# A change to a kernel

A Trainium2 kernel in Tile. Each change is traced through the code before it is run; then its result is given, and at the end why.

## The inputs

From the reference program:

~~~python
D_MODEL = 1024
BATCH = 1
SEQ = 128
DEPTH = 2
DEC_BATCH = 1
DEC_SEQ = 1024
PAST_LEN = 128
GRID_W = 64
N_EVEN = (DEPTH + 1) // 2
N_ODD = DEPTH // 2
EPS = 1e-6
HEAD_DIM = 64
A_Q_HEADS = 8
A_KV_HEADS = 2
A_GROUPS = A_Q_HEADS // A_KV_HEADS
WINDOW = 128
BLOCK = 128
ROPE_BASE = 10000.0
NEG_INF = -1e30
B_HEADS = 4
B_DK = 64
B_DV = 128
GLA_RANK = 16
GLA_NORMALIZER = 16.0
GLA_CHUNK = 64
A_WIDTH = A_Q_HEADS * HEAD_DIM
B_WIDTH = B_HEADS * B_DV
MIX_WIDTH = A_WIDTH + B_WIDTH
SIZES_EVEN = (A_Q_HEADS * HEAD_DIM, A_KV_HEADS * HEAD_DIM, A_KV_HEADS * HEAD_DIM,
              B_HEADS * B_DK, B_HEADS * B_DK, B_HEADS * B_DV, B_HEADS * B_DV, 2 * GLA_RANK)
P_EVEN = sum(SIZES_EVEN)
D_RNN = D_MODEL
LRU_BLOCK_W = 256
LRU_BLOCKS = D_RNN // LRU_BLOCK_W
CONV_W = 4
LRU_C = 8.0
D_FF = ((8 * D_MODEL + 3 * 256 - 1) // (3 * 256)) * 256
kernel_name = 'hybrid_diffusion_prefix_step'
~~~

The reference program's inputs, by name, type and shape:

~~~text
x_prompt: float32 [1, 128, 1024]
x_sample: float32 [1, 1024, 1024]
c: float32 [1, 1024]
cache_k: float32 [1, 1, 128, 2, 64]
cache_v: float32 [1, 1, 128, 2, 64]
state_gla: float32 [1, 1, 2, 4, 64, 128]
state_lru: float32 [1, 1, 2, 1024]
c_ctx: float32 [1024]
w_ada: float32 [2, 1024, 6144]
b_ada: float32 [2, 6144]
norm_mix: float32 [2, 1024]
norm_ffn: float32 [2, 1024]
w_in_even: float32 [1, 1024, 2336]
attn_sink: float32 [1, 8]
w_alpha: float32 [1, 2, 16, 256]
b_alpha: float32 [1, 2, 256]
gla_gain: float32 [1, 512]
w_out_even: float32 [1, 1024, 1024]
w_in_odd: float32 [1, 1024, 2048]
conv_w: float32 [1, 4, 1024]
conv_b: float32 [1, 1024]
w_gate_a: float32 [1, 2, 4, 256, 256]
b_gate_a: float32 [1, 2, 1024]
w_gate_x: float32 [1, 2, 4, 256, 256]
b_gate_x: float32 [1, 2, 1024]
lru_lambda: float32 [1, 2, 1024]
w_out_odd: float32 [1, 1024, 1024]
w_ffn_in: float32 [2, 1024, 5632]
w_ffn_out: float32 [2, 2816, 1024]
norm_final: float32 [1024]
~~~

## The kernel

This version passes the check below. Parts that the changes do not touch are left out, as marked.

~~~python
import contextlib
import functools
import numpy as np
import concourse.bass as bass
from concourse import mybir
F32 = mybir.dt.float32
F32R = mybir.dt.float32r
BF16 = mybir.dt.bfloat16
U8 = mybir.dt.uint8
AF = mybir.ActivationFunctionType
ALU = mybir.AluOpType
D = 1024
TC = 128
TL = 1024
T = TC + TL
CW = 384
NCH = T // CW
SB = T // 2
HW = SB // 2
HQ = HW // 2
U = T
NU = 34
DFF = 2816
NFF = DFF // 128
EPS = 1e-6
C_BADA = 0
C_NMIX = 96
C_NFFN = 112
C_NFIN = 128
C_CONVW = 136
C_CONVB = 168
C_BGA = 176
C_BGX = 192
C_LAM = 208
C_H0 = 224
C_GAIN = 240
C_BALPHA = 244
C_SINK = 248
NCOL = 256
def body(tc, A):
    nc = tc.nc
    ve, sc, pe, gp, sy = nc.vector, nc.scalar, nc.tensor, nc.gpsimd, nc.sync
    def f_(ap):
        return ap.bitcast(F32)
    with contextlib.ExitStack() as ctx:
        st = ctx.enter_context(tc.tile_pool(name="st", bufs=1))
        pu = ctx.enter_context(tc.tile_pool(name="pu", bufs=1))
        pw = ctx.enter_context(tc.tile_pool(name="pw", bufs=2))
        pt = ctx.enter_context(tc.tile_pool(name="pt", bufs=5))
        pm = ctx.enter_context(tc.tile_pool(name="pm", bufs=4, space=bass.MemoryType.PSUM))
        dr = ctx.enter_context(tc.tile_pool(name="dr", bufs=1, space=bass.MemoryType.DRAM))
        cols = st.tile([128, NCOL], F32, name="cols")
        mods = st.tile([128, 192], F32, name="mods")
        scp = st.tile([128, 8, 32], F32, name="scp")
        sel = st.tile([128, 32], F32, name="sel")
        ones = st.tile([128, 128], F32, name="ones")
        ident = st.tile([128, 128], F32, name="ident")
        epst = st.tile([128, 1], F32, name="epst")
        sct = st.tile([128, 8, 2], F32, name="sct")
        small = st.tile([128, 128], F32, name="small")
        stl = st.tile([128, 16], F32, name="stl")
        mq = st.tile([128, 2, 128], U8, name="mq")
        dls = st.tile([128, 36], F32, name="dls")
        dls0 = st.tile([128, 36], F32, name="dls0")
        pair = {}
        def up(i, dt=F32):
            pair[i] = pu.tile([128, 2 * U], dt, tag=f"u{i}", name=f"u{i}", bufs=1)
            return pair[i]
        def us(i, dt=F32):
            if i in (0, 32):
                return up(i, dt)[:, :U]
            if i in (1, 33):
                return pair[i - 1][:, U:]
            return pu.tile([128, U], dt, tag=f"u{i}", name=f"u{i}", bufs=1)
        def tmp(n=CW):
            t = pt.tile([128, CW], F32, name="t")
            return t[:, :n]
        wide = [0, 8]
        def mmps():
            if wide[0]:
                wide[0] = wide[0] % 8 + 1
                if wide[0] > 3 and wide[0] <= wide[1]:
                    return aux(*(("X", 2), ("X", 2), ("S", 2), ("S", 2), ("O", 1))[wide[0] - 4])
                if wide[0] > wide[1]:
                    wide[0] = 1
            return pm.tile([128, 512], F32, name="mm", bufs=3)
        def tmpa(n=CW):
            t = pt.tile([128, CW], F32, name="ta", bufs=3)
            return t[:, :n]
        def aux(tag="S", bufs=2):
            return pm.tile([128, 512], F32, name=tag, bufs=bufs)
        def uc(i, dt=F32):
            return pu.tile([128, D], dt, tag=f"c{i}", name=f"c{i}", bufs=1)
        wext = []
        wpos = [0]
        def wtile():
            if wext:
                wpos[0] = (wpos[0] + 1) % (4 + len(wext))
                if wpos[0] >= 4:
                    i = wext[wpos[0] - 4]
                    return uc(i - 100, F32R) if i >= 100 else us(i, F32R)[:, :D]
            return pw.tile([128, D], F32R, name="w", bufs=4)
        wcopy = [sc.copy]
        def wload(ap, n=D, slots=None, he=None):
            raw = pw.tile([128, D], F32, name="raw", bufs=3)
            sy.dma_start(out=raw[:, :n], in_=ap)
            if slots:
                hi, lo = us(slots[0], F32R), us(slots[1], F32R)
            else:
                hi, lo = wtile(), wtile()
            (he or wcopy[0])(hi[:, :n], raw[:, :n])
            gp.tensor_tensor(out=lo[:, :n], in0=raw[:, :n], in1=f_(hi[:, :n]), op=ALU.subtract)
            return hi, lo
        def split(hi, lo, src, e=None):
            sc.copy(hi, src)
            return (e or ve).tensor_tensor(out=lo, in0=src, in1=f_(hi), op=ALU.subtract)
        def mm3(ps, wh, wl, hh, hl, first, last):
            pe.matmul(ps, wh, hh, start=first, stop=False)
            pe.matmul(ps, wh, hl, start=False, stop=False)
            pe.matmul(ps, wl, hh, start=False, stop=last)
        def segs(a, w):
            return [(0, 128, 0), (128, w, 1)] if a == 0 else [(0, w, 1)]
        def mod(l, j, cond, k, n=1):
            i = ((l * 6 + j) * 2 + cond) * 8 + k
            return mods[:, i:i + n]
        def ch(c):
            return slice(c * CW, (c + 1) * CW)
        sy.dma_start(out=sct, in_=A["cvecT"])
        sy.dma_start(out=cols, in_=A["cols"])
        sy.dma_start(out=ident, in_=A["ident"])
        ve.memset(ones, 1.0)
        ve.memset(epst, EPS)
        sc.activation(out=sct, in_=sct, func=AF.Silu)
        X = [us(16 + k) for k in range(8)]
        def load_x(c):
            for k in range(8):
                sy.dma_start(out=X[k][:, ch(c)], in_=A["xT"][k, :, ch(c)])
        load_x(0)
        ve.memset(scp, 0.0)
        ve.tensor_copy(scp[:, :, 0:2], sct)
        ve.tensor_reduce(sel, ident.rearrange("p (g c) -> p c g", g=4), axis=mybir.AxisListType.X, op=ALU.add)
        def ada_unit(l, u, raws=None, tag="mm"):
            ps = aux(tag, 3 if tag == "mm" else 2)
            for p in range(4):
                raw = raws[p] if raws else uc(aring[0] % 2)
                aring[0] += 1
                raw = raw[:, :D]
                sy.dma_start(out=raw, in_=A["w_ada"][l, u, p])
                for i in range(2):
                    k = 2 * p + i
                    g = k % 4
                    pe.matmul(ps[32 * g:32 * g + 32, :], scp[:, k], raw[:, i * 512:(i + 1) * 512], start=k < 4, stop=k >= 4)
            th = [tmp(256), tmp(256)]
            for i in range(2):
                sc.copy(th[i], ps[:, i * 256:(i + 1) * 256])
            ps2 = ps[:, 0:8]
            for c in range(4):
                pe.matmul(ps2[:, 2 * c:2 * c + 2], th[c // 2][:, c % 2 * 128:(c % 2 + 1) * 128], sel[:, 0:2],
                          start=True, stop=True)
            j, k0 = u // 2, (u % 2) * 4
            m = mods[:, (l * 6 + j) * 16:(l * 6 + j + 1) * 16].rearrange("p (c k) -> p c k", c=2)[:, :, k0:k0 + 4]
            b = C_BADA + l * 48 + j * 8 + k0
            ve.tensor_tensor(out=m, in0=ps2.rearrange("p (k c) -> p c k", c=2),
                             in1=cols[:, None, b:b + 4].to_broadcast([128, 2, 4]), op=ALU.add)
            if j in (1, 4):
                n0 = (C_NMIX if j == 1 else C_NFFN) + l * 8 + k0
                ve.scalar_tensor_tensor(m, m, 1.0, cols[:, None, n0:n0 + 4].to_broadcast([128, 2, 4]),
                                        op0=ALU.add, op1=ALU.mult)
        aring = [0]
        def ada_all():
            for l in range(2):
                for u in range(12):
                    if l or u >= 4:
                        yield ada_unit(l, u)
        adaq = ada_all()
        def ada_step(n=1):
            for _ in range(n):
                next(adaq, None)
        def rstd_r(sq, n, tag, w=CW, keep="r"):
            ps = aux(tag) if tag else mmps()
            m = w // 3
            for b in range(3):
                pe.matmul(ps[0:m, CW + b:CW + b + 1], sq[:, b * m:(b + 1) * m], ones[:, 0:1], start=True, stop=True)
            r = pt.tile([128, 4], F32, name=keep, bufs=3)[0:m, :3]
            sc.activation(out=r, in_=ps[0:m, CW:CW + 3], func=AF.Sqrt, scale=1.0 / n, bias=epst[0:m, 0:1])
            ve.reciprocal(r, r)
            return r, ps
        def rstd_b(r, ps, w=CW):
            m = w // 3
            for b in range(3):
                pe.matmul(ps[:, b * m:(b + 1) * m], r[:, b:b + 1].to_broadcast([m, 128]), ident[0:m, 0:m],
                          start=True, stop=True)
            return ps[:, :w]
        def sumsq(X, a, w, out=None):
# ... lines 195 to 206 left out
        def rstd_of(X, a, w=CW):
            r, ps = rstd_r(sumsq(X, a, w), D, "S", w)
            sd = tmp(w)
            sc.copy(sd, rstd_b(r, ps, w))
            return sd
        def norm_k(l, which, X, H, c, k, rs, inplace=False):
            jsh = 0 if which == 0 else 3
            a = c * CW
            xn = X[k][:, ch(c)] if inplace else tmp()
            ins = gp.tensor_tensor(out=xn, in0=X[k][:, ch(c)], in1=rs, op=ALU.mult)
            h = tmp()
            for s0, s1, cond in segs(a, CW):
                aa, sh = mod(l, jsh + 1, cond, k), mod(l, jsh, cond, k)
                sc.activation(out=H[0][k][:, a + s0:a + s1], in_=xn[:, s0:s1], func=AF.Identity, scale=aa, bias=sh)
                ve.tensor_scalar(h[:, s0:s1], xn[:, s0:s1], aa, sh, op0=ALU.mult, op1=ALU.add)
            ve.tensor_tensor(out=H[1][k][:, ch(c)], in0=h, in1=f_(H[0][k][:, ch(c)]), op=ALU.subtract)
            return ins
        def norm(l, which, X, H, c, inplace=False, rs=None):
            if rs is None:
                rs = rstd_of(X, c * CW)
            for k in range(8):
                ins = norm_k(l, which, X, H, c, k, rs, inplace)
            return ins
        def hslots(s):
            return [us(i, F32R) for i in s[:8]], [us(i, F32R) for i in s[8:]]
        def projc(w, H, evict, c):
            hi, lo = w
            ps = mmps()
            for k in range(8):
                s = slice(k * 128, (k + 1) * 128)
                mm3(ps[:, :CW], hi[:, s], lo[:, s], H[0][k][:, ch(c)], H[1][k][:, ch(c)], k == 0, k == 7)
            evict(c, ps[:, :CW])
        def proj(w, H, evict):
            for c in range(NCH):
                projc(w, H, evict, c)
        def proj2(ws, H, evicts):
            for c in range(NCH):
                for w, ev in zip(ws, evicts):
                    projc(w, H, ev, c)
        def resid(l, j, X, n, a, w, ps, alt=False):
            for s0, s1, cond in segs(a, w):
                x = X[n][:, a + s0:a + s1]
                if alt:
                    y = tmpa(s1 - s0)
                    sc.mul(y, ps[:, s0:s1], mod(l, j, cond, n))
                    gp.tensor_tensor(out=x, in0=x, in1=y, op=ALU.add)
                else:
                    ve.scalar_tensor_tensor(x, ps[:, s0:s1], mod(l, j, cond, n), x, op0=ALU.mult, op1=ALU.add)
        def outproj(wmain, nk, nper, mix, l, j, X, spans, pst=None):
            for n0 in range(0, 8, nper):
                hi, lo = wload(wmain[n0 // nper], nper * nk * 128)
                for n in range(n0, n0 + nper):
                    for a, w, o in spans:
                        ps = (pst or mmps)()
                        for i in range(nk):
                            s = slice(((n - n0) * nk + i) * 128, ((n - n0) * nk + i + 1) * 128)
                            mm3(ps[:, :w], hi[:, s], lo[:, s], mix[i][0][:, o:o + w], mix[i][1][:, o:o + w],
                                i == 0, i == nk - 1)
                        resid(l, j, X, n, a, w, ps)
        def outlast(ws, ms, l, j, X, spans, after, pst=None):
# ... lines 267 to 278 left out
        CHS = [(c * CW, CW, c * CW) for c in range(NCH)]
        HCHS = [(h * HW, HW, h * HW) for h in range(4)]
        queue = []
        def spread(r, o):
            sc.copy(o, rstd_b(r, mmps(), HW))
            return o
        def operands(l, X, sb, tslots, stg, rs):
            T, S = [], {}
# ... lines 287 to 301 left out
            def step(kt):
# ... lines 303 to 308 left out
                o = slice(kt * HW, (kt + 1) * HW)
                def put(i, src):
                    sc.copy(T[i][0][:, o], src)
                    (gp if i in (0, 4, 5) else ve).tensor_tensor(out=T[i][1][:, o], in0=src, in1=f_(T[i][0][:, o]),
                                                                 op=ALU.subtract)
# ... lines 314 to 325 left out
            def after(a, w):
                if a < SB:
                    acc[a] = sumsq(X, a, w)
            def rstd(a):
                r[a] = rstd_r(acc[a], D, None, HW, "rh")[0]
            def first():
                rstd(HW)
                t, _, step = operands(l, X, 0, tslots, stg, [spread(r[a], tmp(HW)) for a in (0, HW)])
                T.append(t)
                queue.extend(functools.partial(step, kt) for kt in range(1, 4))
                step(0)
            queue.extend([lambda: None] * 3 + [functools.partial(rstd, 0)] + [lambda: None] * 1 + [first])
            return T, after
        def ffn(l, X, T, tslots, stg, mslots, ext, bg, mid, after, finish=None):
            G = 3
            M = {}
            def fin(f, T):
# ... lines 343 to 345 left out
                for u in (f, NFF + f):
                    r = pw.tile([128, D], F32, name="raw", bufs=3)
# ... lines 348 to 368 left out
                def wp(t, i):
                    return [x[:, i * 512:(i + 1) * 512] for x in t]
                P = ((wp((ah, al), 0), 0), (wp((ah, al), 1), 4), (wp((s12h, s12l), 1), 1), (wp((s12h, s12l), 0), 2),
                     (wp((s34h, s34l), 0), 3), (wp((s34h, s34l), 1), 5), ((a2[:, :512], a2[:, 512:]), 6))
                def mms(ps, j, kt):
                    (wh, wl), i = P[j]
                    s, t = slice(kt * 128, (kt + 1) * 128), slice(kt * HW, (kt + 1) * HW)
                    mm3(ps, wh[:, s], wl[:, s], T[i][0][:, t], T[i][1][:, t], kt == 0, kt == 3)
# ... lines 377 to 383 left out
                def add(o, x, j):
                    if j in pss:
                        ps = pss[j]
                    else:
                        ps = mmps()[:, :HW]
                        for kt in range(4):
                            mms(ps, j, kt)
                    if x is None:
                        sc.copy(o, ps)
                    else:
                        ve.tensor_tensor(out=o, in0=x, in1=ps, op=ALU.add)
                    return ps
# ... lines 396 to 444 left out
        d_vb = dr.tile([9, 128, 512], F32, name="d_vb")
        d_qa = dr.tile([4, 128, T], F32, name="d_qa")
        d_b = dr.tile([4, 128, T], F32, name="d_b")
        d_qk = dr.tile([4, 128, T], F32, name="d_qk")
        d_r = dr.tile([4, 128, T], F32, name="d_r")
        d_oa = dr.tile([4, 128, T], F32, name="d_oa")
        d_x = dr.tile([8, 128, T], F32, name="d_x")
        d_y = dr.tile([8, 128, T], F32, name="d_y")
        land = [None, None]
        def etm_land(q):
            land[q] = us(32 + q)
            sy.dma_start(out=land[q][:, :1088], in_=A["w_etm"][0, q])
        for u, s0 in ((0, 8), (2, 12)):
            ada_unit(0, u, [us(s0 + p) for p in range(4)], "X")
        rs = rstd_of(X, 0)
        etm_land(0)
        for u, ss in ((1, (4, 5, 6, 7)), (3, (28, 29, 30, 31))):
            ada_unit(0, u, [us(i) for i in ss], "X")
        etm_land(1)
        H = [[None] * 8, [None] * 8]
        for k in range(8):
            H[0][k], H[1][k] = us(k, F32R), us(8 + k, F32R)
            norm_k(0, 0, X, H, 0, k, rs, inplace=True)
        W = [[[us(24 + (hf * 2 + q) * 2 + part, F32R) for part in range(2)] for q in range(2)] for hf in range(2)]
        for hf in range(2):
            if hf == 1:
                load_x(1)
            for q in range(2):
                wh, wl = W[hf][q]
                for i, s in enumerate((slice(0, 544), slice(544, 1088))):
                    if hf == 0:
                        raw = land[q][:, s]
                    else:
                        raw = pw.tile([128, D], F32, name="raw", bufs=3)[:, :544]
# ... lines 479 to 483 left out
        for blk in range(9):
# ... lines 485 to 503 left out
        for b0, b1 in ((0, 4), (4, 8), (8, 9)):
# ... lines 505 to 509 left out
        RM = us(23)
# ... lines 511 to 515 left out
        sy.dma_start(out=walp, in_=A["w_alp"])
# ... lines 517 to 530 left out
        for hd in range(4):
            gla_pre(hd)
        COS, SIN = us(16), us(17)
        sy.dma_start(out=COS[:, :TL], in_=A["rope"][0])
        sy.dma_start(out=SIN[:, :TL], in_=A["rope"][1])
        def rope(t):
            x = t[:, TC:T]
            r = us(19)[:, :TL]
            ve.stream_shuffle(r, x, [(i + 16) % 32 for i in range(32)])
            ve.tensor_tensor(out=x, in0=x, in1=COS[:, :TL], op=ALU.mult)
            gp.tensor_tensor(out=r, in0=r, in1=SIN[:, :TL], op=ALU.mult)
            ve.tensor_tensor(out=x, in0=x, in1=r, op=ALU.add)
        def ev_to(t):
            def ev(c, ps):
                sc.copy(t[:, ch(c)], ps)
            return ev
        KA, VST = us(18), us(20)
        proj(wload(A["w_ef"][4]), H, ev_to(KA))
        sy.dma_start(out=A["o_ck"], in_=KA[:, :TC])
        rope(KA)
        proj(wload(A["w_ef"][5]), H, ev_to(VST))
        sy.dma_start(out=A["o_cv"], in_=VST[:, :TC])
        KK = [[us(24 + g * 2 + part, F32R) for part in range(2)] for g in range(2)]
        VA = [us(28, F32R), us(29, F32R)]
        SM = us(30, F32R)
        cst = tmpa(256)
        sy.dma_start(out=cst[:, 0:128], in_=A["cache_v"])
        sy.dma_start(out=cst[:, 128:256], in_=A["cache_k"])
        split(SM[:, 0:128], SM[:, 128:256], cst[:, 0:128])
        def va(part, blk):
            if blk == 9:
                return SM[:, part * 128:part * 128 + 128]
            return VA[part][:, blk * 128:(blk + 1) * 128]
        def kkc(g, part):
            o = 256 + (g * 2 + part) * 128
            return SM[:, o:o + 128]
        for b0, b1 in ((0, 4), (4, 8), (8, 9)):
            ps = aux()
            n = (b1 - b0) * 128
            for b in range(b0, b1):
                pe.transpose(ps[:, (b - b0) * 128:(b - b0 + 1) * 128], VST[:, b * 128:(b + 1) * 128], ident)
            split(VA[0][:, b0 * 128:b1 * 128], VA[1][:, b0 * 128:b1 * 128], ps[:, :n])
        def kstack(src, dst_hi, dst_lo, g):
            p = slice(g * 64, g * 64 + 64)
            for q in range(2):
                sc.copy(dst_hi[q * 64:q * 64 + 64], src[p])
            for q in range(2):
                ve.tensor_tensor(out=dst_lo[q * 64:q * 64 + 64], in0=src[p], in1=f_(dst_hi[p]), op=ALU.subtract)
        for g in range(2):
            kstack(KA[:, TC:T], KK[g][0][:, 0:TL], KK[g][1][:, 0:TL], g)
# ... lines 581 to 587 left out
        nsink = small[:, 0:8]
# ... lines 589 to 591 left out
        sy.dma_start(out=amask, in_=A["amask"])
        qblk = {}
        def attention(b):
# ... lines 595 to 615 left out
            else:
                left, right = b > 0, b < 7
                nk = 2 + left + right
                mk = amask[:, 128 if left else 256:640] if right else amask[:, 0:384]
                k0 = (b - 1 if left else b) * 128
                wo, co = (0, 256) if right else (128, 0)
            w = nk * 128
            for g in range(2):
                i0 = 16 + ((b + 1) % 2) * 48 + g * 24
                mx, ssum, es, negm, den = (small[:, i0 + 4 * n:i0 + 4 * n + 4] for n in range(5))
                PU = [us(18 + 2 * g + n) for n in range(2)]
                P = [PU[i // 2][:, (i % 2) * 512:(i % 2) * 512 + w] for i in range(4)]
                for i in range(4):
                    h = 4 * g + i
                    ps = aux()
                    for part in range(2):
                        fl = dict(start=part == 0, stop=part == 1)
                        kk = KK[g][part]
                        if b < 0:
                            pe.matmul(ps[:, 0:128], qs[:, h], kkc(g, part), **fl)
                        else:
                            pe.matmul(ps[:, wo:wo + 256], qs[:, h], kk[:, k0:k0 + 256], **fl)
                    for part in range(2):
# ... lines 639 to 645 left out
                        elif b >= 0:
                            pe.matmul(ps[:, co:co + 128], qs[:, h], kk[:, TL:U], **fl)
                    if b < 0:
                        ve.tensor_reduce(mx[:, i:i + 1], ps[:, 0:w], axis=mybir.AxisListType.X, op=ALU.max)
                        src = ps[:, 0:w]
                    else:
                        ve.tensor_tensor_reduce(P[i], ps[:, 0:w], mk, 1.0, -3.0e38, ALU.add, ALU.max,
                                                accum_out=mx[:, i:i + 1])
                        src = P[i]
                    ve.scalar_tensor_tensor(negm[:, i:i + 1], mx[:, i:i + 1], -0.125, nsink[:, h:h + 1],
                                            op0=ALU.mult, op1=ALU.min)
                    sc.activation(out=P[i], in_=src, func=AF.Exp, scale=0.125, bias=negm[:, i:i + 1],
                                  accum_out=ssum[:, i:i + 1])
                ve.tensor_tensor(out=es, in0=sink[:, 4 * g:4 * g + 4], in1=negm, op=ALU.add)
                sc.activation(out=es, in_=es, func=AF.Exp)
                ve.tensor_tensor(out=den, in0=ssum, in1=es, op=ALU.add)
                ve.reciprocal(den, den)
                for i in range(4):
                    ve.tensor_scalar(P[i], P[i], den[:, i:i + 1], None, op0=ALU.mult)
                po = aux("O", 1)
                for kb in range(nk):
                    px = aux("X", 2)
                    for i in range(4):
                        pe.transpose(px[:, i * 128:(i + 1) * 128], P[i][:, kb * 128:(kb + 1) * 128], ident)
                    t = us(((11, 14) if b == 7 else (22, 32))[ptr[0] % 2], F32R)
                    ptr[0] += 1
                    ph, pl = t[:, 0:512], t[:, 512:1024]
                    split(ph, pl, px)
                    if b < 0:
                        vb = 0
                    elif kb == (nk - 1 if right else 0):
                        vb = 9
                    else:
                        vb = 1 + k0 // 128 + kb - (0 if right else 1)
                    pe.matmul(po, va(0, vb), ph, start=kb == 0, stop=False)
                    pe.matmul(po, va(0, vb), pl, start=False, stop=False)
                    pe.matmul(po, va(1, vb), ph, start=False, stop=kb == nk - 1)
                pv = po.rearrange("p (i t) -> p i t", i=4)
                ost = tmpa(256).rearrange("p (j t) -> p j t", j=2)
                for p in range(2):
                    sc.copy(ost[p * 64:p * 64 + 64], pv[g * 64:g * 64 + 64, p:4:2])
                sy.dma_start(out=d_oa[2 * g:2 * g + 2, :, a:a + 128].rearrange("j p t -> p j t"), in_=ost)
        ptr = [0]
        def ev_spill(dst, by):
            def ev(c, ps):
                t = tmp()
                if c != 1:
                    sc.mul(t, ps, by)
                else:
                    ve.tensor_scalar(t, ps, by, None, op0=ALU.mult)
                sy.dma_start(out=dst[:, ch(c)], in_=t)
            return ev
        GRP = ((0, 4), (4, 8), (8, 9))
        SETS = ((2, 8, 3, 4, 9, 15, 11, 0), (5, 8, 6, 7, 9, 10, 14, 32))
        G = {}
        atr = [0]
        def gla_init():
            mqf = tmpa(256)
            sy.dma_start(out=mqf, in_=A["gmask"])
            ve.tensor_copy(mq.rearrange("p a b -> p (a b)"), mqf)
            G["AT"] = [us(12), us(13)]
            for t in G["AT"]:
                gp.memset(t[:, :1024], 0.0)
        def gla_a(hd):
# ... lines 710 to 749 left out
            sini = pt.tile([128, CW], F32, name="ta", bufs=3)
# ... lines 751 to 753 left out
            KV = up(spr)
# ... lines 755 to 778 left out
        def gla_b(hd):
            qt, kt, vb3, KV, d0, sb = G[hd]
            F, Bk = slice(0, 64), slice(64, 128)
            D0 = us(sb)
            sc.copy(D0.rearrange("p (v c) -> p v c", c=18), d0[:, None, :].to_broadcast([128, 64, 18]))
            for vh in range(2):
                kv = KV[:, vh * U:(vh + 1) * U]
                ve.tensor_tensor_scan(kv[F], D0[F], kv[F], 0.0, op0=ALU.mult, op1=ALU.add)
                ve.tensor_tensor_scan(kv[Bk, ::-1], D0[Bk, ::-1], kv[Bk, ::-1], 0.0, op0=ALU.mult, op1=ALU.add)
            G[hd] = (qt, kt, vb3, KV.rearrange("p (v c) -> p v c", c=18))
        def gla_c(hd):
            qt, kt, vb3, s3 = G[hd]
            def S(c):
                return s3[:, :, c]
            o32 = G[hd] = us(SETS[hd % 2][6])
            for b0, b1 in ((0, 4), (4, 8), (8, 9)):
                nb = b1 - b0
                t = G["AT"][atr[0] % 2]
                atr[0] += 1
                af, ab = t[:, 0:512], t[:, 512:1024]
                for q, at in ((0, af), (1, ab)):
                    ps = aux("X", 2)
                    p = slice(q * 64, q * 64 + 64)
                    for b in range(b0, b1):
                        pe.matmul(ps[:, (b - b0) * 128:(b - b0 + 1) * 128], kt[p, b * 128:(b + 1) * 128],
                                  qt[p, b * 128:(b + 1) * 128], start=True, stop=True)
                    ve.copy_predicated(at[:, :nb * 128].rearrange("p (b i) -> p b i", b=nb),
                                       mq[:, q:q + 1].to_broadcast([128, nb, 128]),
                                       ps[:, :nb * 128].rearrange("p (b i) -> p b i", b=nb))
                po = aux("O", 1)
                for b in range(b0, b1):
                    o = (b - b0) * 128
                    pe.matmul(po[:, o:o + 128], vb3[:, b], af[:, o:o + 128], start=True, stop=False)
                    pe.matmul(po[:, o:o + 128], vb3[:, b], ab[:, o:o + 128], start=False, stop=False)
                    for c in (2 * b, 2 * b + 1):
                        oc = o + (c % 2) * 64
                        pe.matmul(po[:, oc:oc + 64], S(c), qt[:, c * 64:(c + 1) * 64], start=False, stop=c % 2 == 1)
                sc.copy(o32[:, b0 * 128:b1 * 128], po[:, :nb * 128])
        def gla_d(hd):
            o32 = G[hd]
            gain = cols[:, C_GAIN + hd:C_GAIN + hd + 1]
            if hd == 3:
                OB[3] = (us(22, F32R), us(23, F32R))
            for c in range(NCH):
                s = tmpa()
                sc.activation(out=s, in_=o32[:, ch(c)], func=AF.Square)
                pb = rstd_b(*rstd_r(s, 128, "S"))
                sd = tmpa()
                ve.scalar_tensor_tensor(sd, pb, gain, o32[:, ch(c)], op0=ALU.mult, op1=ALU.mult)
                rt = tmpa()
                sy.dma_start(out=rt, in_=d_r[hd][:, ch(c)])
                ve.tensor_tensor(out=sd, in0=sd, in1=rt, op=ALU.mult)
                if hd == 3:
                    split(OB[3][0][:, ch(c)], OB[3][1][:, ch(c)], sd)
                else:
                    sy.dma_start(out=d_ob[hd][:, ch(c)], in_=sd)
        def ev_silu(dst):
            def ev(c, ps):
                t = tmp()
                sc.activation(out=t, in_=ps, func=AF.Silu)
                sy.dma_start(out=dst[:, ch(c)], in_=t)
            return ev
        d_ob = dr.tile([3, 128, T], F32, name="d_ob")
        OB = {}
        for i in range(9):
            attention(i - 1)
            if i < 8:
                proj(wload(A["w_ef"][6 + i]), H, ev_spill(d_qk[i], 0.125 if i < 2 else 1.0) if i < 4 else ev_silu(d_r[i - 4]))
            if i >= 5:
                ada_step(2)
            if i == 8:
                gla_init()
                gla_a(0)
        OA = [(us(16 + 2 * j, F32R), us(17 + 2 * j, F32R)) for j in range(4)]
        for j in range(4):
            for c in range(NCH):
                t = tmp()
                sy.dma_start(out=t, in_=d_oa[j][:, ch(c)])
                split(OA[j][0][:, ch(c)], OA[j][1][:, ch(c)], t, gp)
        X = [us(24 + k) for k in range(8)]
        for k in range(8):
            sy.dma_start(out=X[k], in_=A["xT"][k])
        def out_a(n0):
            hi, lo = wload(A["w_eo"][n0 // 2])
            for n in (n0, n0 + 1):
                for c in range(NCH):
                    ps = mmps()
                    for i in range(4):
                        s = slice(((n - n0) * 4 + i) * 128, ((n - n0) * 4 + i + 1) * 128)
                        mm3(ps[:, :CW], hi[:, s], lo[:, s], OA[i][0][:, ch(c)], OA[i][1][:, ch(c)], i == 0, i == 3)
                    resid(0, 2, X, n, c * CW, CW, ps)
        gla_b(0)
        gla_a(1)
        gla_c(0)
        ada_step(3)
        gla_b(1)
        gla_d(0)
        out_a(0)
        gla_a(2)
        gla_c(1)
        ada_step(3)
        gla_b(2)
        gla_d(1)
        out_a(2)
        gla_a(3)
        gla_c(2)
        ada_step(3)
        gla_b(3)
        gla_d(2)
        out_a(4)
        gla_c(3)
        ada_step(3)
        gla_d(3)
        out_a(6)
        for hd in range(3):
            OB[hd] = (us(16 + 2 * hd, F32R), us(17 + 2 * hd, F32R))
            for c in range(NCH):
                t = tmp()
                sy.dma_start(out=t, in_=d_ob[hd][:, ch(c)])
                split(OB[hd][0][:, ch(c)], OB[hd][1][:, ch(c)], t, gp)
        ws = [wload(A["w_eo1"][i], slots=(32, 33) if i == 2 else None) for i in range(3)]
        wide[0] = 1
# ... lines 901 to 905 left out
        def spill_x(c):
            for k in range(8):
                sy.dma_start(out=d_x[k][:, ch(c)], in_=X[k][:, ch(c)])
        rt0, pend = [], []
        def mid0(rt):
            rt0.append(rt)
            H1.extend(hslots(list(range(16))))
            spill_x(0)
            rt0.append(norm(1, 0, X, H1, 0, rs=rt[:, ch(0)]))
        def after_f0(a, w):
            if a >= SB:
                rw = sumsq(X, a, w, rt0[0][:, a:a + w])
                pend.append((functools.partial(rstd_r, rw, D, None, w, "rh"), rw))
        def norm_rest(c):
            for f, rw in (pend[:1], pend[1:])[c - 1]:
                spread(f()[0], rw)
            spill_x(c)
            norm(1, 0, X, H1, c, rs=rt0[0][:, ch(c)])
# ... lines 924 to 931 left out
        sc.activation(out=t0, in_=t0, func=AF.Exp)
        ve.tensor_scalar(t1, t0, 1.0, None, op0=ALU.add)
        sc.activation(out=t2, in_=t1, func=AF.Ln)
        ve.tensor_scalar(t1, t1, -1.0, None, op0=ALU.add)
        ve.tensor_scalar(t3, t1, 0.0, None, op0=ALU.is_equal)
        ve.tensor_tensor(out=t1, in0=t1, in1=t3, op=ALU.add)
        ve.tensor_tensor(out=t2, in0=t2, in1=t3, op=ALU.add)
        ve.reciprocal(t1, t1)
        ve.tensor_tensor(out=t2, in0=t2, in1=t1, op=ALU.mult)
        ve.tensor_tensor(out=t2, in0=t2, in1=t0, op=ALU.mult)
        ve.tensor_scalar(t0, lam, -1.0, 0.0, op0=ALU.mult, op1=ALU.max)
        ve.tensor_tensor(out=t2, in0=t2, in1=t0, op=ALU.add)
        ve.tensor_scalar(c8, t2, 8.0, None, op0=ALU.mult)
        ve.tensor_scalar(nc8, t2, -8.0, None, op0=ALU.mult)
        SEG = ((0, TC), (TC, T))
        UT, UC, UHL = {}, {}, {}
        def ev_tov(t):
            def ev(c, ps):
                ve.tensor_copy(t[:, ch(c)], ps)
            return ev
        def uproj(blk, f):
            UT[f] = us(16 + f)
            proj(wload(A["w_oi"][8 + 2 * blk + f]), H1, ev_tov(UT[f]))
        def conv(blk):
            for f in range(2):
                j = 2 * blk + f
                x = UT[f]
                y = UC[f] = us(18 + f)
                def w(i):
                    return cols[:, C_CONVW + i * 8 + j:C_CONVW + i * 8 + j + 1]
# ... lines 962 to 970 left out
        d_g = dr.tile([8, 128, T], F32, name="d_g")
        d_yg = dr.tile([6, 2, 128, T], F32, name="d_yg")
        YG = {}
        def gates(blk, dr_):
            hi, lo = wload(A["w_g"][dr_, blk])
            st_ = {}
# ... lines 977 to 1044 left out
        def gproj(j):
            def ev(c, ps):
                g = tmp()
                sc.activation(out=g, in_=ps, func=AF.Gelu_apprx_tanh)
                sy.dma_start(out=d_g[j][:, ch(c)], in_=g)
            proj(wload(A["w_oi"][j]), H1, ev)
        def ygload(j, s0):
            YG[j] = (us(s0, F32R), us(s0 + 1, F32R))
            for i in range(2):
                gp.dma_start(out=YG[j][i], in_=d_yg[j, i])
# ... lines 1055 to 1066 left out
        for blk in range(3):
# ... lines 1068 to 1080 left out
        sy.dma_start(out=A["o_lru"], in_=stl)
# ... lines 1082 to 1092 left out
        def after_f1(a, w):
            if a >= SB + HW:
                late.append((a, w, rstd_all(X1, a, w)))
            elif a >= SB:
                row = us(30)[:, :w]
                sc.copy(row, rstd_b(*rstd_r(sumsq(X1, a, w), D, "S", w), w))
                late.append((a, w, row))
            if a + w == T:
                for z in late:
                    finish(*z, [us(28), us(29)] if z[0] >= SB + HW else None)
# ... lines 1103 to 1133 left out
_OUTS = {"o_y": (8, 128, T), "o_ck": (128, 128), "o_cv": (128, 128), "o_gla": (4, 128, 128), "o_lru": (128, 16)}
def prep(i):
    i = {k: np.asarray(v) for k, v in i.items()}
    c_ = np.ascontiguousarray
    f = np.float32
    def colv(a):
        return a.reshape(-1, 128).T
    P = {}
    def units(w, kk=8):
        return c_(w.reshape(kk, 128, -1, 128).transpose(2, 1, 0, 3)).reshape(-1, 128, kk * 128)
    x = np.concatenate([i["x_prompt"][0], i["x_sample"][0]], axis=0)
    P["xT"] = c_(x.T).reshape(8, 128, T)
    P["cvecT"] = c_(np.stack([i["c_ctx"], i["c"][0]]).reshape(2, 8, 128).transpose(2, 1, 0))
    ba = i["b_alpha"][0].reshape(2, 4, 64).transpose(1, 0, 2).reshape(4 * 128)
    P["cols"] = c_(np.concatenate([
        colv(i["b_ada"].reshape(-1)), colv(i["norm_mix"]), colv(i["norm_ffn"]), colv(i["norm_final"]),
        colv(i["conv_w"][0]), colv(i["conv_b"][0]), colv(i["b_gate_a"][0]), colv(i["b_gate_x"][0]),
        colv(i["lru_lambda"][0]), colv(i["state_lru"][0, 0]), colv(i["gla_gain"][0]), colv(ba),
        np.broadcast_to(i["attn_sink"][0][None], (128, 8))], axis=1))
    P["w_ada"] = c_(i["w_ada"].reshape(2, 4, 2, 128, 12, 512).transpose(0, 4, 1, 3, 2, 5)).reshape(2, 12, 4, 128, 1024)
    we = i["w_in_even"][0]
    P["w_etm"] = c_(np.concatenate([we[:, 1280:1792], we[:, 2304:2336]], axis=1)
                    .reshape(2, 4, 128, 2, 272).transpose(3, 0, 2, 1, 4)).reshape(2, 2, 128, 1088)
    P["w_ef"] = units(np.concatenate([we[:, 0:1280], we[:, 1792:2304]], axis=1))
    al = np.zeros((32, 4, 128), f)
    wa = i["w_alpha"][0].reshape(2, 16, 4, 64)
    for d in range(2):
        al[d * 16:(d + 1) * 16, :, d * 64:(d + 1) * 64] = wa[d]
# ... lines 1162 to 1179 left out
    colsn = np.tile(np.arange(64, dtype=f), 16)
# ... lines 1181 to 1183 left out
    sgn = np.tile(np.concatenate([-np.ones(16, f), np.ones(16, f)]), 2)
    cs, sn = np.cos(ang).T, (np.sin(ang) * sgn).T
    P["rope"] = c_(np.stack([np.tile(cs, (2, 1)), np.tile(sn, (2, 1))]).astype(f))
# ... lines 1187 to 1195 left out
def post(r):
    y = np.asarray(r["o_y"]).reshape(1024, T).T
    yp, ys = np.ascontiguousarray(y[:TC])[None], np.ascontiguousarray(y[TC:])[None]
    ck = np.ascontiguousarray(np.asarray(r["o_ck"]).T).reshape(1, 1, 128, 2, 64)
    cv = np.ascontiguousarray(np.asarray(r["o_cv"]).T).reshape(1, 1, 128, 2, 64)
    gl = np.ascontiguousarray(np.asarray(r["o_gla"]).reshape(4, 2, 64, 128).transpose(1, 0, 2, 3)).reshape(1, 1, 2, 4, 64, 128)
    lr = np.ascontiguousarray(np.asarray(r["o_lru"]).T).reshape(1, 1, 2, 1024)
    return yp, ys, ck, cv, gl, lr
def kernel(**inputs):
# ... lines 1205 to 1207 left out
    P = prep(inputs)
    nc = _bacc.Bacc("TRN2", target_bir_lowering=False, num_devices=1)
    arrays, A = {}, {}
    for n, a in P.items():
        arrays[f"in_{n}_dram"] = a
        A[n] = nc.dram_tensor(f"in_{n}_dram", a.shape, mybir.dt.from_np(a.dtype), kind="ExternalInput").ap()
    for n, s in _OUTS.items():
        A[n] = nc.dram_tensor(f"out_{n}_dram", s, F32, kind="ExternalOutput").ap()
# ... lines 1216 to 1220 left out
~~~

## The check

Each version is built for the chip and then run in the instruction-level simulator with its race detector on. The run must end, and the outputs must be finite and agree with the reference within bounds. A version can fail by a data race, a semaphore race, a deadlock, NaN or inf, wrong values, a read of memory that it has not written, or a refusal by the build. The simulator fills memory that was never written with NaN and refuses most reads of bytes that still belong to an earlier tile. Tile gives a tile its slot at its first write; tiles of one tag take their slots in the order in which the code first writes them, while other ready work may be reordered; a deadlock over slots is found when the kernel is built.

## Change 1, to the kernel above

~~~diff
--- before.py
+++ after.py
@@ -141,36 +141,35 @@
         ve.tensor_reduce(sel, ident.rearrange("p (g c) -> p c g", g=4), axis=mybir.AxisListType.X, op=ALU.add)
         def ada_unit(l, u, raws=None, tag="mm"):
             ps = aux(tag, 3 if tag == "mm" else 2)
-            for p in range(4):
-                raw = raws[p] if raws else uc(aring[0] % 2)
-                aring[0] += 1
-                raw = raw[:, :D]
+            for p in range(2):
+                if raws:
+                    raw = raws[p]
+                else:
+                    raw = uc(aring[0] % 2)
+                    aring[0] += 1
                 sy.dma_start(out=raw, in_=A["w_ada"][l, u, p])
-                for i in range(2):
-                    k = 2 * p + i
-                    g = k % 4
-                    pe.matmul(ps[32 * g:32 * g + 32, :], scp[:, k], raw[:, i * 512:(i + 1) * 512], start=k < 4, stop=k >= 4)
-            th = [tmp(256), tmp(256)]
-            for i in range(2):
-                sc.copy(th[i], ps[:, i * 256:(i + 1) * 256])
-            ps2 = ps[:, 0:8]
-            for c in range(4):
-                pe.matmul(ps2[:, 2 * c:2 * c + 2], th[c // 2][:, c % 2 * 128:(c % 2 + 1) * 128], sel[:, 0:2],
-                          start=True, stop=True)
-            j, k0 = u // 2, (u % 2) * 4
-            m = mods[:, (l * 6 + j) * 16:(l * 6 + j + 1) * 16].rearrange("p (c k) -> p c k", c=2)[:, :, k0:k0 + 4]
+                for g in range(4):
+                    pe.matmul(ps[32 * g:32 * g + 32, :256], scp[:, 4 * p + g], raw[:, g * 256:(g + 1) * 256],
+                              start=p == 0, stop=p == 1)
+            th = tmp(256)
+            sc.copy(th, ps[:, :256])
+            ps2 = ps[:, 256:260]
+            for c in range(2):
+                pe.matmul(ps2[:, 2 * c:2 * c + 2], th[:, c * 128:(c + 1) * 128], sel[:, 0:2], start=True, stop=True)
+            j, k0 = u // 4, (u % 4) * 2
+            m = mods[:, (l * 6 + j) * 16:(l * 6 + j + 1) * 16].rearrange("p (c k) -> p c k", c=2)[:, :, k0:k0 + 2]
             b = C_BADA + l * 48 + j * 8 + k0
             ve.tensor_tensor(out=m, in0=ps2.rearrange("p (k c) -> p c k", c=2),
-                             in1=cols[:, None, b:b + 4].to_broadcast([128, 2, 4]), op=ALU.add)
+                             in1=cols[:, None, b:b + 2].to_broadcast([128, 2, 2]), op=ALU.add)
             if j in (1, 4):
                 n0 = (C_NMIX if j == 1 else C_NFFN) + l * 8 + k0
-                ve.scalar_tensor_tensor(m, m, 1.0, cols[:, None, n0:n0 + 4].to_broadcast([128, 2, 4]),
+                ve.scalar_tensor_tensor(m, m, 1.0, cols[:, None, n0:n0 + 2].to_broadcast([128, 2, 2]),
                                         op0=ALU.add, op1=ALU.mult)
         aring = [0]
         def ada_all():
             for l in range(2):
-                for u in range(12):
-                    if l or u >= 4:
+                for u in range(24):
+                    if l or u >= 8:
                         yield ada_unit(l, u)
         adaq = ada_all()
         def ada_step(n=1):
@@ -454,12 +453,14 @@
         def etm_land(q):
             land[q] = us(32 + q)
             sy.dma_start(out=land[q][:, :1088], in_=A["w_etm"][0, q])
-        for u, s0 in ((0, 8), (2, 12)):
-            ada_unit(0, u, [us(s0 + p) for p in range(4)], "X")
+        hraw = [us(i)[:, :D] for i in (8, 9, 10, 11, 12, 13, 14, 15)]
+        hraw += [us(i)[:, :D] for i in (4, 5, 6, 7, 28, 29, 30, 31)]
+        for n, u in enumerate((0, 4, 1, 5)):
+            ada_unit(0, u, hraw[2 * n:2 * n + 2], "X")
         rs = rstd_of(X, 0)
         etm_land(0)
-        for u, ss in ((1, (4, 5, 6, 7)), (3, (28, 29, 30, 31))):
-            ada_unit(0, u, [us(i) for i in ss], "X")
+        for n, u in enumerate((2, 6, 3, 7)):
+            ada_unit(0, u, hraw[8 + 2 * n:10 + 2 * n], "X")
         etm_land(1)
         H = [[None] * 8, [None] * 8]
         for k in range(8):
@@ -551,16 +552,15 @@
         proj(wload(A["w_ef"][5]), H, ev_to(VST))
         sy.dma_start(out=A["o_cv"], in_=VST[:, :TC])
         KK = [[us(24 + g * 2 + part, F32R) for part in range(2)] for g in range(2)]
-        VA = [us(28, F32R), us(29, F32R)]
+        VA = us(28)
         SM = us(30, F32R)
         cst = tmpa(256)
         sy.dma_start(out=cst[:, 0:128], in_=A["cache_v"])
         sy.dma_start(out=cst[:, 128:256], in_=A["cache_k"])
-        split(SM[:, 0:128], SM[:, 128:256], cst[:, 0:128])
-        def va(part, blk):
-            if blk == 9:
-                return SM[:, part * 128:part * 128 + 128]
-            return VA[part][:, blk * 128:(blk + 1) * 128]
+        VC = us(29)[:, :128]
+        sc.copy(VC, cst[:, 0:128])
+        def va(blk):
+            return VC if blk == 9 else VA[:, blk * 128:(blk + 1) * 128]
         def kkc(g, part):
             o = 256 + (g * 2 + part) * 128
             return SM[:, o:o + 128]
@@ -569,7 +569,7 @@
             n = (b1 - b0) * 128
             for b in range(b0, b1):
                 pe.transpose(ps[:, (b - b0) * 128:(b - b0 + 1) * 128], VST[:, b * 128:(b + 1) * 128], ident)
-            split(VA[0][:, b0 * 128:b1 * 128], VA[1][:, b0 * 128:b1 * 128], ps[:, :n])
+            ve.tensor_copy(VA[:, b0 * 128:b1 * 128], ps[:, :n])
         def kstack(src, dst_hi, dst_lo, g):
             p = slice(g * 64, g * 64 + 64)
             for q in range(2):
@@ -625,6 +625,7 @@
                 mx, ssum, es, negm, den = (small[:, i0 + 4 * n:i0 + 4 * n + 4] for n in range(5))
                 PU = [us(18 + 2 * g + n) for n in range(2)]
                 P = [PU[i // 2][:, (i % 2) * 512:(i % 2) * 512 + w] for i in range(4)]
+                srcs = []
                 for i in range(4):
                     h = 4 * g + i
                     ps = aux()
@@ -652,44 +653,50 @@
                         ve.tensor_tensor_reduce(P[i], ps[:, 0:w], mk, 1.0, -3.0e38, ALU.add, ALU.max,
                                                 accum_out=mx[:, i:i + 1])
                         src = P[i]
-                    ve.scalar_tensor_tensor(negm[:, i:i + 1], mx[:, i:i + 1], -0.125, nsink[:, h:h + 1],
+                    srcs.append(src)
+                    if i % 2 == 0:
+                        continue
+                    ve.scalar_tensor_tensor(negm[:, i - 1:i + 1], mx[:, i - 1:i + 1], -0.125, nsink[:, h - 1:h + 1],
                                             op0=ALU.mult, op1=ALU.min)
-                    sc.activation(out=P[i], in_=src, func=AF.Exp, scale=0.125, bias=negm[:, i:i + 1],
-                                  accum_out=ssum[:, i:i + 1])
+                    for n in (i - 1, i):
+                        sc.activation(out=P[n], in_=srcs[n], func=AF.Exp, scale=0.125, bias=negm[:, n:n + 1],
+                                      accum_out=ssum[:, n:n + 1])
                 ve.tensor_tensor(out=es, in0=sink[:, 4 * g:4 * g + 4], in1=negm, op=ALU.add)
                 sc.activation(out=es, in_=es, func=AF.Exp)
                 ve.tensor_tensor(out=den, in0=ssum, in1=es, op=ALU.add)
                 ve.reciprocal(den, den)
-                for i in range(4):
-                    ve.tensor_scalar(P[i], P[i], den[:, i:i + 1], None, op0=ALU.mult)
+                dg = DG[g]
+                ve.tensor_tensor(out=dg.rearrange("p (i t) -> p i t", i=4), in0=ident[:, None, :].to_broadcast([128, 4, 128]),
+                                 in1=den[:, :, None].to_broadcast([128, 4, 128]), op=ALU.mult)
                 po = aux("O", 1)
                 for kb in range(nk):
                     px = aux("X", 2)
                     for i in range(4):
-                        pe.transpose(px[:, i * 128:(i + 1) * 128], P[i][:, kb * 128:(kb + 1) * 128], ident)
-                    t = us(((11, 14) if b == 7 else (22, 32))[ptr[0] % 2], F32R)
+                        pe.matmul(px[:, i * 128:(i + 1) * 128], P[i][:, kb * 128:(kb + 1) * 128],
+                                  dg[:, i * 128:(i + 1) * 128], start=True, stop=True)
+                    ph = us(((11, 14) if b == 7 else (22, 32))[ptr[0] % 2])[:, 0:512]
                     ptr[0] += 1
-                    ph, pl = t[:, 0:512], t[:, 512:1024]
-                    split(ph, pl, px)
+                    (sc.copy if ptr[0] % 3 else ve.tensor_copy)(ph, px)
                     if b < 0:
                         vb = 0
                     elif kb == (nk - 1 if right else 0):
                         vb = 9
                     else:
                         vb = 1 + k0 // 128 + kb - (0 if right else 1)
-                    pe.matmul(po, va(0, vb), ph, start=kb == 0, stop=False)
-                    pe.matmul(po, va(0, vb), pl, start=False, stop=False)
-                    pe.matmul(po, va(1, vb), ph, start=False, stop=kb == nk - 1)
+                    pe.matmul(po, va(vb), ph, start=kb == 0, stop=kb == nk - 1)
                 pv = po.rearrange("p (i t) -> p i t", i=4)
                 ost = tmpa(256).rearrange("p (j t) -> p j t", j=2)
                 for p in range(2):
                     sc.copy(ost[p * 64:p * 64 + 64], pv[g * 64:g * 64 + 64, p:4:2])
                 sy.dma_start(out=d_oa[2 * g:2 * g + 2, :, a:a + 128].rearrange("j p t -> p j t"), in_=ost)
         ptr = [0]
+        DG = [us(33)[:, :512], us(29)[:, 128:640]]
         def ev_spill(dst, by):
             def ev(c, ps):
                 t = tmp()
-                if c != 1:
+                if by is None:
+                    ve.tensor_copy(t, ps)
+                elif c != 1:
                     sc.mul(t, ps, by)
                 else:
                     ve.tensor_scalar(t, ps, by, None, op0=ALU.mult)
@@ -819,33 +826,30 @@
             gain = cols[:, C_GAIN + hd:C_GAIN + hd + 1]
             if hd == 3:
                 OB[3] = (us(22, F32R), us(23, F32R))
+            rts = [tmp() for c in range(NCH)]
+            for c in range(NCH):
+                sy.dma_start(out=rts[c], in_=d_r[hd][:, ch(c)])
+            for c in range(NCH):
+                sc.activation(out=rts[c], in_=rts[c], func=AF.Silu)
             for c in range(NCH):
                 s = tmpa()
                 sc.activation(out=s, in_=o32[:, ch(c)], func=AF.Square)
                 pb = rstd_b(*rstd_r(s, 128, "S"))
                 sd = tmpa()
                 ve.scalar_tensor_tensor(sd, pb, gain, o32[:, ch(c)], op0=ALU.mult, op1=ALU.mult)
-                rt = tmpa()
-                sy.dma_start(out=rt, in_=d_r[hd][:, ch(c)])
-                ve.tensor_tensor(out=sd, in0=sd, in1=rt, op=ALU.mult)
+                ve.tensor_tensor(out=sd, in0=sd, in1=rts[c], op=ALU.mult)
                 if hd == 3:
                     split(OB[3][0][:, ch(c)], OB[3][1][:, ch(c)], sd)
                 else:
                     sy.dma_start(out=d_ob[hd][:, ch(c)], in_=sd)
-        def ev_silu(dst):
-            def ev(c, ps):
-                t = tmp()
-                sc.activation(out=t, in_=ps, func=AF.Silu)
-                sy.dma_start(out=dst[:, ch(c)], in_=t)
-            return ev
         d_ob = dr.tile([3, 128, T], F32, name="d_ob")
         OB = {}
         for i in range(9):
             attention(i - 1)
             if i < 8:
-                proj(wload(A["w_ef"][6 + i]), H, ev_spill(d_qk[i], 0.125 if i < 2 else 1.0) if i < 4 else ev_silu(d_r[i - 4]))
-            if i >= 5:
-                ada_step(2)
+                proj(wload(A["w_ef"][6 + i]), H, ev_spill(d_qk[i], 0.125 if i < 2 else 1.0) if i < 4 else ev_spill(d_r[i - 4], None))
+            if i >= 4:
+                ada_step(3)
             if i == 8:
                 gla_init()
                 gla_a(0)
@@ -870,24 +874,24 @@
         gla_b(0)
         gla_a(1)
         gla_c(0)
-        ada_step(3)
+        ada_step(7)
         gla_b(1)
         gla_d(0)
         out_a(0)
         gla_a(2)
         gla_c(1)
-        ada_step(3)
+        ada_step(7)
         gla_b(2)
         gla_d(1)
         out_a(2)
         gla_a(3)
         gla_c(2)
-        ada_step(3)
+        ada_step(7)
         gla_b(3)
         gla_d(2)
         out_a(4)
         gla_c(3)
-        ada_step(3)
+        ada_step(100)
         gla_d(3)
         out_a(6)
         for hd in range(3):
@@ -1150,7 +1154,7 @@
         colv(i["conv_w"][0]), colv(i["conv_b"][0]), colv(i["b_gate_a"][0]), colv(i["b_gate_x"][0]),
         colv(i["lru_lambda"][0]), colv(i["state_lru"][0, 0]), colv(i["gla_gain"][0]), colv(ba),
         np.broadcast_to(i["attn_sink"][0][None], (128, 8))], axis=1))
-    P["w_ada"] = c_(i["w_ada"].reshape(2, 4, 2, 128, 12, 512).transpose(0, 4, 1, 3, 2, 5)).reshape(2, 12, 4, 128, 1024)
+    P["w_ada"] = c_(i["w_ada"].reshape(2, 2, 4, 128, 24, 256).transpose(0, 4, 1, 3, 2, 5)).reshape(2, 24, 2, 128, 1024)
     we = i["w_in_even"][0]
     P["w_etm"] = c_(np.concatenate([we[:, 1280:1792], we[:, 2304:2336]], axis=1)
                     .reshape(2, 4, 128, 2, 272).transpose(3, 0, 2, 1, 4)).reshape(2, 2, 128, 1088)
~~~

### Trace

1. Hunks, in order.
 - `ada_unit`: 24 units of 256 columns instead of 12 of 512. Touches `ps` (tags "mm" or "X"), `scp`, one `tmp(256)`, `ps2 = ps[:, 256:260]`, `mods`; `ada_all` starts at `u >= 8`.
 - Opening units: `hraw` is a list of 16 slices of tags u8..u15, u4..u7, u28..u31.
 - V operands: `VA = us(28)` in F32, `VC = us(29)[:, :128]`, new `va(blk)`; the split into SM[:, 0:256] goes, and the V transposes evict into VA with one copy.
 - Attention: `srcs`; `negm` in pairs; `DG[g]` as a diagonal of `den`; `px` by matmul; `ph` from u22/u32 or u11/u14; one matmul into `po`.
 - `DG = [us(33)[:, :512], us(29)[:, 128:640]]`; `ev_spill` with `by is None`.
 - `gla_d`: three `rts` tiles of tag "t", Silu moved there; `ev_silu` removed.
 - `ada_step` counts; `prep` layout of `w_ada`.

2. `ada_unit` indices. The host gives axes (l, p, g, row, u, col), transposed to (l, u, p, row, g, col), so `raw[:, g*256:(g+1)*256]` holds model rows (4p+g)*128.. and matches `scp[:, 4 * p + g]`. For u=5: j=1, k0=2, columns 1280..1535, which are features 2 and 3 of vector 1. `m` is [128,2,2] and `ps2` viewed as "p (k c)" is [128,2,2]. These agree.

3. Does `start=p == 0` for four g in one bank wipe a neighbour? Output g covers partitions 32g..32g+31, one quadrant each. The Trainium skill's PSUM page says the cleared region is the bank on the quadrants written, so the four groups are independent. Later, `ps2` starts in columns 256:260 clear bits but not data, and they read `th`, so they follow the copy from `ps[:, :256]`. No sum is lost.

4. Are all modulation units made in time? The opening handles u = 0,4,1,5 and 2,6,3,7, which is j=0 and j=1 in full, before `norm_k(0, 0, ...)`. The queue holds 16 + 24 = 40 units. Steps: i = 4..8 gives 15, three sevens give 36, `ada_step(100)` ends it. The `out_a` calls need j=2 (u 8..11), the first four. The count is sufficient.

5. `hraw` slots: first trip `hraw[0:2]` is u8,u9; last of the first loop `hraw[6:8]` is u14,u15; the second loop runs from `hraw[8:10]` (u4,u5) to `hraw[14:16]` (u30,u31). Each tag is named once in the list, and each tile is written by its DMA before its matmul. Creating the objects early takes no slot. That part is sound.

6. V operands. VA is written by `ve.tensor_copy(VA[:, b0 * 128:b1 * 128], ps[:, :n])` for blocks 0..8, and VC by `sc.copy(VC, cst[:, 0:128])`. `va(9)` returns VC. Both, and `ph`, are F32, so the `po` matmul has one dtype. Names and bytes are filled before the first read.

7. Exponent pairing. At i=1, `negm[:, 0:2]` is formed from `mx[:, 0:2]` and `nsink[:, h-1:h+1]`, then both activations run. For b<0 the sources are two `aux()` tiles of tag "S" with two buffers, both held until i=1 and freed before i=2 writes. At i=3 the same happens. No third "S" tile is needed while two are held.

8. The diagonal: `dg` gets ident times den, and px = P.T @ diag(den) gives the transposed, scaled P. The arithmetic is right. The question is who owns the bytes of DG.
 `us(29)` falls to `return pu.tile([128, U], dt, tag=f"u{i}", name=f"u{i}", bufs=1)`: every call is a new tile. VC is a slice of one u29 tile (call it A). DG[1] is a slice of a second u29 tile (B), although the columns 0:128 and 128:640 look as though one tile were shared. The tag has one slot.

9. Follow A and B. A takes the slot at `sc.copy(VC, ...)`. B is first written in attention(-1), g=1, by the `ve.tensor_tensor(out=dg...)`. That write needs A released, and A's release follows all its accessors. Readers of A: each attention with b >= 0, both g, at `vb = 9`, to the last in attention(7), g=1.
 Attention(0), g=1 computes `px` from `dg` = B, then `ph` from `px`, then `pe.matmul(po, va(vb), ph, ...)` with VC. So a reader of A needs data from B, and B's first write needs that reader finished. This is a cycle independent of schedule.

10. DG[0] likewise. `us(33)` returns `pair[i - 1][:, U:]`, the second half of whichever u32 tile `pair[32]` holds when DG is built; call it C. C is written and read at g=0 of every attention from b=-1 to b=7. Meanwhile `us(((11, 14) if b == 7 else (22, 32))[ptr[0] % 2])` calls `up(32, dt)`, which makes a new u32 tile at each odd `ptr`. By attention(0), with nk = 3 on the printed branch (b > 0 false, right true), an odd `ptr` has certainly occurred. The new u32 tile with bufs=1 waits for C's release; C's last access lies in attention(7), g=0, and attention(7) needs what earlier blocks deliver through the shared "O", "X" and small tiles.
 Within one block the tie is direct too: the new tile's `ph` feeds `po` (tag "O", one buffer), and later `po` tiles cannot be written until that one is read out. A second cycle, then. Part of `attention` is left out (nk for b<0), which only moves the first odd `ptr`, not its existence.

11. Could the failure show as a stale read instead? B is written before it is read in each trip, and its write can never get the slot, so no read of foreign bytes is reached first. The stall over slots is found when the kernel is built.

12. Remaining places. `gla_d` holds three "t" tiles of five, with no other `tmp` inside the function; `s` and `sd` take two of three "ta". `d_r` is now spilled raw by `ev_spill(d_r[i - 4], None)` with Silu applied once, after the load. `by is None` is tested before `sc.mul`. These add no fault.

13. Weighing. The arithmetic of the change, its layouts and unit counts are consistent. The slots are not: two live tiles share the single-slot tag u29, and DG[0] keeps a u32 tile alive while new u32 tiles are requested. Both waits close on themselves on every schedule, the u29 one directly through `dg` → `px` → `ph` → `va(9)`. The forecast is a deadlock over tile slots, reported at build.

Verdict before the run: it deadlocks (chance of passing: 3 in 100).

### Result

The version deadlocked.

~~~text
DeadlockException: Deadlock detected!
Tile u24_4227 (needed by I-4235, InstDMACopy from kernel.py::864) is waiting for a slot of tag 'u24' (without tag= or offset=, a tile's tag is its name) of pool 'pu' (bufs=1); all of that tag's slots are held by u24_1361.
Tile u25_4228 (needed by I-4236, InstDMACopy from kernel.py::864) is waiting for a slot of tag 'u25' (without tag= or offset=, a tile's tag is its name) of pool 'pu' (bufs=1); all of that tag's slots are held by u25_1362.
Tile u26_4229 (needed by I-4237, InstDMACopy from kernel.py::864) is waiting for a slot of tag 'u26' (without tag= or offset=, a tile's tag is its name) of pool 'pu' (bufs=1); all of that tag's slots are held by u26_1363.
Tile u27_4230 (needed by I-4238, InstDMACopy from kernel.py::864) is waiting for a slot of tag 'u27' (without tag= or offset=, a tile's tag is its name) of pool 'pu' (bufs=1); all of that tag's slots are held by u27_1364.
Tile u28_4231 (needed by I-4239, InstDMACopy from kernel.py::864) is waiting for a slot of tag 'u28' (without tag= or offset=, a tile's tag is its name) of pool 'pu' (bufs=1); all of that tag's slots are held by u28_1365.
Tile u31_2975 (needed by I-2976, InstDMACopy from kernel.py::604) is waiting for a slot of tag 'u31' (without tag= or offset=, a tile's tag is its name) of pool 'pu' (bufs=1); all of that tag's slots are held by u31_2433.
Tile u29_1778 (needed by I-1857, InstTensorTensor from kernel.py::669) is waiting for a slot of tag 'u29' (without tag= or offset=, a tile's tag is its name) of pool 'pu' (bufs=1); all of that tag's slots are held by u29_1370.
Tile u20_2034 (needed by I-2041, InstCustomDveAnt from kernel.py::653) is waiting for a slot of tag 'u20' (without tag= or offset=, a tile's tag is its name) of pool 'pu' (bufs=1); all of that tag's slots are held by u20_1829.
[cut]
~~~

## Trying a fix

Step 9 found it: u29_1778 is DG[1]'s tile, needed by I-1857 at line 669, the `dg` write; u29_1370 is VC's. Step 10's u32 cycle is not in the printed part of the cut message. One u29 tile holds VC and both diagonals: 128 + 512 + 512 = 1152 columns.

~~~diff
--- before.py
+++ after.py
@@ -558,5 +558,6 @@
         sy.dma_start(out=cst[:, 0:128], in_=A["cache_v"])
         sy.dma_start(out=cst[:, 128:256], in_=A["cache_k"])
-        VC = us(29)[:, :128]
+        VD = us(29)
+        VC = VD[:, :128]
         sc.copy(VC, cst[:, 0:128])
         def va(blk):
@@ -691,5 +692,5 @@
                 sy.dma_start(out=d_oa[2 * g:2 * g + 2, :, a:a + 128].rearrange("j p t -> p j t"), in_=ost)
         ptr = [0]
-        DG = [us(33)[:, :512], us(29)[:, 128:640]]
+        DG = [VD[:, 128:640], VD[:, 640:1152]]
         def ev_spill(dst, by):
             def ev(c, ps):
~~~

VC and both diagonals now belong to one u29 tile, so writing a diagonal requests no slot. No diagonal keeps an old u32 tile, so `ph` can rotate through u32 as before. The columns are disjoint and end exactly at U = 1152. The tile lives through attention(7), as VA[1] did. The remaining risk is a second fault in left-out lines, or in the earlier modulation units, that the deadlock hid; it looks modest. Chance of passing: 85 in 100.

The patched version passed the check.

The pass confirms that `VC` and both diagonals can share one u29 tile through `attention(7)`, and that the deadlock hid no second fault that the check finds; the patched version was not run on a chip. The patch cures the fault and gives up no part of the change. Both parts of the new `DG` line ran together, so the pass does not prove that moving DG[0] off `us(33)` was needed by itself.

## Why change 1 failed

The deciding rule is in the code: `us(29)` ends in `pu.tile(..., bufs=1)`, so each call is a new tile of a one-slot tag, and disjoint columns of two such tiles share nothing. Before the change the cached values lay in `SM`, `VA[1]` was the only u29 tile live through attention, and the P tiles were scaled in place, so no diagonal was needed.

On a chip. The build stops while the instructions are being ordered, so no program exists and nothing reaches a chip.

The trace in hindsight. Steps 8 and 9 decided it, and the message confirms the u29 wait. Recounted: 16 + 24 = 40 units, 15 + 21 = 36 before `ada_step(100)`, u=5 gives j=1, k0=2.

Step 10, the u32 cycle, is supported by the code but not by the printed part of the message; it also rests partly on left-out lines, which could reassign `pair[32]`. The patched version does not have it, as `us(33)` is gone from `DG`. The result agrees with step 11: the build stops before any stale read. Steps 2 to 7 and 12 fit the patched version, which passes; of what they examine, the patch changes only the call that `VC` is sliced from, not its columns or its values.

To carry over. When a change carves long-lived slices with a helper that creates a new tile per call under a one-slot tag, check that slices meant to live together come from one call, and trace whether any access of the first tile has to wait, directly or through other tiles, for a write to the second.
